# A change to a kernel

A Trainium2 kernel in raw Bass. Each change is traced through the code before it is run; then its result is given, and at the end why.

## The inputs

From the reference program:

~~~python
D_MODEL = 2048
BATCH = 1
SEQ = 256
DEPTH = 1
CHUNK = 64
N_META = 16
Q_BLOCK = 128
N_BRANCH = 2
BRANCH_WIDTH = D_MODEL // 2
HD_A = 128
H_A = BRANCH_WIDTH // HD_A
KV_A = H_A // 2
ROT_A = HD_A // 4
H_IDX = D_MODEL // 128
D_IDX = 64
ROT_IDX = D_IDX // 4
TOPK_MAX = 256
DK_B = 128
H_B = BRANCH_WIDTH // DK_B
DV_B = BRANCH_WIDTH // H_B
ROPE_THETA = 500000.0
EPS = 1e-6
SPLIT_SIZES = (H_A * HD_A, KV_A * HD_A, KV_A * HD_A, BRANCH_WIDTH,
               H_IDX * D_IDX, D_IDX, H_IDX,
               H_B * DK_B, H_B * DK_B, H_B * DV_B, BRANCH_WIDTH,
               N_BRANCH * D_MODEL)
N_IN = sum(SPLIT_SIZES)
GRID_W = 64
HEAD_DIM = 128
N_Q_HEADS = 8
N_KV_HEADS = 2
Q_PER_KV = N_Q_HEADS // N_KV_HEADS
ATTN_W = N_Q_HEADS * HEAD_DIM
KV_W = N_KV_HEADS * HEAD_DIM
ROPE_THETA_2 = 10000.0
HYENA_W = D_MODEL - ATTN_W
HYENA_GROUPS = 8
HYENA_ORDER = 2
SHORT_TAPS = 3
FILTER_EMB = 33
FILTER_HIDDEN = 64
DECAY_TARGET = 1e-2
FAST_DECAY_PCT = 0.3
def setup_inputs(seed=0):
    out = dict(first_inputs(seed))
    for name, value in second_inputs(seed + 1).items():
        if name != "x":
            out[name + "_2"] = value
    return out
def setup_inputs(seed=0):
    import zlib
    import numpy as np
    out = dict(_drawn_inputs(seed))
    spreads = {}
    factors = {'hgrn_lb_logits': 8.0,
     'norm_g': 3.246,
     'q_norm_g': 8.0,
     'k_norm_g': 8.0,
     'idx_k_norm_g': 5.973,
     'hgrn_out_norm_g': 17.35,
     'b_gate_2': 64.0,
     'hy_conv_b_2': 52.792,
     'flt_b1_2': 64.0,
     'flt_b2_2': 64.0,
     'flt_b3_2': 64.0,
     'flt_freq_2': 64.0,
     'q_norm_g_2': 37.091,
     'k_norm_g_2': 28.661,
     'mix_norm_g_2': 2.901,
     'flt_w1_2': 8.0,
     'flt_w2_2': 8.0,
     'flt_w3_2': 8.0,
     'flt_w4_2': 8.0,
     'ffn_norm_g_2': 8.0}
    for name, (base, spread) in spreads.items():
        noise = np.random.default_rng([zlib.crc32(name.encode()), seed]).standard_normal(out[name].shape)
        drawn = base * np.exp(spread * noise) if base else spread * noise
        out[name] = __import__('jax').numpy.asarray(drawn.astype(out[name].dtype))
    for name, factor in factors.items():
        out[name] = (out[name] * factor).astype(out[name].dtype)
    return out
~~~

## The kernel

This version passes the check below. Parts that the changes do not touch are left out, as marked.

~~~python
import math
from contextlib import ExitStack
import numpy as np
import concourse.bass as bass
from concourse import mybir
F32 = mybir.dt.float32
F32R = mybir.dt.float32r
I32 = mybir.dt.int32
ALU = mybir.AluOpType
ACT = mybir.ActivationFunctionType
AX_X = mybir.AxisListType.X
P = 128
D = 2048
T = 256
NT = T // P
META = 16
TM = META + T
KT = D // P
W = 512
EPS = 1e-6
BW = D // 2
BKT = BW // P
HA, KVA, HD = 8, 4, 128
HI, DI = 16, 64
TOPK = 64
CHUNK = 64
# ... lines 27 to 33 stand in the diff
HQ2, HKV2 = 8, 2
U_W = 3 * BW
PROJ2_W = U_W + BW + 2 * HKV2 * HD
FEATS, HID = 33, 64
# ... lines 38 to 45 left out
def hybrid_layers(nc, a, out):
    ctx = ExitStack()
    with ctx:
        base = 4224
        spot = [base]
        def at(name, shape, dt, offset):
            return nc.alloc_sbuf_tensor_at(name, shape, dt, offset=offset)
        def place(name, shape, dt=F32):
            t = at(name, shape, dt, spot[0])
            spot[0] += -(-4 * int(np.prod(shape[1:])) // 32) * 32
            return t
        raw = place("raw", [P, 4, 4, W])
# ... lines 58 to 60 left out
        h_hi = place("h_hi", [P, KT, TM], F32R)
        h_lo = place("h_lo", [P, KT, TM], F32R)
        x1_at = spot[0]
        x1 = place("x1", [P, NT, D])
        ident = place("ident", [P, P])
        vec_a = place("vec_a", [P, 96])
# ... lines 67 to 69 left out
        g_k = place("g_k", [P, HD])
        g_i = place("g_i", [P, DI])
        g_o = place("g_o", [P, HD])
        g_q2 = place("g_q2", [P, HD])
# ... lines 74 to 81 stand in the diff
        ones = place("ones", [P, 1])
        ms = place("ms", [P, 16])
        rt = place("rt", [P, 16])
        rs = place("rs", [P, 16])
# ... lines 86 to 96 left out
        KB = 1024
        y0 = d0 + 56 * KB
        assert y0 + 32 * KB <= nc.sbuf_usable_end, (y0 + 32 * KB, nc.sbuf_usable_end)
        y_hi = at("y_hi", [P, 2, BKT, T], F32R, y0)
        y_lo = at("y_lo", [P, 2, BKT, T], F32R, y0 + 16 * KB)
# ... lines 102 to 107 stand in the diff
        xm = at("xm", [META, D], F32, d0 + 16 * KB)
        junk = at("junk", [P, D], F32, d0 + 32 * KB)
# ... lines 110 to 113 left out
        sq = at("sq", [P, W], F32, d0)
# ... lines 115 to 120 left out
        qb = at("qb", [P, NT, BW], F32, d0 + 46 * KB)
        qa = at("qa", [P, NT, HA * HD], F32, d0 + 22 * KB)
        oa = at("oa", [P, NT, HA * HD], F32, d0 + 22 * KB)
        ka = at("ka", [P, NT, KVA * HD], F32, d0 + 38 * KB)
# ... lines 125 to 134 stand in the diff
        qit = at("qit", [P, HI // 2, T], F32, a0 + 14 * KB)
        kit = at("kit", [P, TM], F32, a0 + 22 * KB)
        wi = at("wi", [P, NT, HI], F32, a0 + 24 * KB + 512)
# ... lines 138 to 163 left out
        f_arg = at("f_arg", [P, P], F32, d0)
# ... lines 165 to 167 left out
        f_h = at("f_h", [P, P], F32, d0 + 2048)
        f_w2 = at("f_w2", [P, P], F32, d0 + 2560)
        f_w3 = at("f_w3", [P, P], F32, d0 + 3072)
        f_w4 = at("f_w4", [P, 2 * BW], F32, d0 + 4 * KB)
# ... lines 172 to 206 left out
        ps = [ctx.enter_context(nc.psum_tensor(f"ps{i}", [P, W], F32)) for i in range(8)]
        def sem(name):
            return ctx.enter_context(nc.semaphore(name))
# ... lines 210 to 218 left out
        kw_done = sem("kw_done")
        kw_lo_kept = sem("kw_lo_kept")
# ... lines 221 to 227 stand in the diff
        split_hi = sem("split_hi")
        split_lo = sem("split_lo")
        half_done = sem("half_done")
        chunk_kept = sem("chunk_kept")
        vec_turned = sem("vec_turned")
# ... lines 233 to 239 left out
        h_lo_kept = sem("h_lo_kept")
# ... lines 241 to 261 left out
        idx_prod = sem("idx_prod")
        idx_relu = sem("idx_relu")
# ... lines 264 to 309 left out
        f_out = sem("f_out")
        f_taps = sem("f_taps")
        f_banks = sem("f_banks")
# ... lines 313 to 345 left out
        w_in, w_branch, w_out = a["w_in"][0], a["w_branch"][0], a["w_out"][0]
        CHUNKS = [(C_QI, W, 0), (C_QI + W, W, 0), (C_QA, W, 0), (C_QA + W, W, 0),
# ... lines 348 to 350 left out
        CHUNK_OF = {c[0]: n for n, c in enumerate(CHUNKS)}
# ... lines 352 to 365 left out
        N_PROJ = Q_P1
# ... lines 367 to 382 stand in the diff
        QT_BANK = [5, 5, 5, 2]
        KA_AT = 8 * CHUNK_OF[C_KA] + KEEP + 2
# ... lines 385 to 403 left out
        TAPS_AT = [8 * Q_OUT1 + 4, 8 * Q_OUT1 + 7]
# ... lines 405 to 407 left out
        OUT_BANK, SPEC_BANK = [2, 5, 6, 7], [5, 6, 7]
# ... lines 409 to 428 left out
        def turned_operand(e):
            def part(w):
# ... lines 431 to 434 left out
        def unit_heads_before(u):
            return sum(len(heads) for _b, heads in IDX_UNITS[:u])
        def tile_rows(w, r0, rows, cols):
            return w[r0:r0 + rows, cols].rearrange("(k p) n -> p k n", p=P)
# ... lines 439 to 445 stand in the diff
                if not first:
                    sp.wait_ge(split_lo, 8 * q + 2 * s - 6)
                dst = raw[:, s, :, 0:width]
                if len(src.shape) == 2:
                    dst = dst.rearrange("p k n -> p (k n)")
                sp.dma_start(dst, src).then_inc(raw_in[s], 16)
            def load_cols(q, w, cols, width=W, first=False):
                for s in range(4):
                    load_unit(q, s, tile_rows(w, s * W, W, cols), width, first)
            def load_branches(q, w0, w1, cols):
                for s in range(4):
                    load_unit(q, s, tile_rows((w0, w1)[s // 2], (s % 2) * W, W, cols))
# ... lines 458 to 468 stand in the diff
            for q, (c0, width, _m) in enumerate(CHUNKS):
                if q:
                    load_cols(q, w_in, slice(c0, c0 + width), width)
# ... lines 472 to 476 left out
            sp.wait_ge(sg_used, 4)
            sp.dma_start(x1[:, :, :], a["x"][0].rearrange("(b p) d -> p b d", p=P)).then_inc(x1_in, 16)
            for j in range(4):
                load_cols(Q_OUT1 + j, w_out, slice(j * W, (j + 1) * W))
            def load_gates(c):
                if c >= 2:
                    sp.wait_ge(gate_biased, c - 1)
# ... lines 484 to 507 left out
            for j in range(4):
                for b in range(NT):
                    sp.wait_ge(final_ready, NT * j + b + 1)
                    sp.dma_start(out[b * P:(b + 1) * P, j * W:(j + 1) * W],
                                 x1[:, b, j * W:(j + 1) * W]).then_inc(out_sem, 16)
            sp.wait_ge(out_sem, 16 * 4 * NT)
        @block.gpsimd
        def _(pool):
            steps = [0]
            def link(ins, before=0):
                steps[0] += 1
                ins.then_inc(gp_step, 1)
                pool.wait_ge(gp_step, before + steps[0])
            const_loads = [
# ... lines 522 to 524 left out
                (stage_a[64:72, :], a["hy_bias_2"].rearrange("o (k p) -> (o k) p", p=P)),
                (stage_a[72:96, :], a["hy_conv_b_2"].rearrange("o (k p) -> (o k) p", p=P)),
# ... lines 527 to 534 stand in the diff
                (g_i[:, :], a["idx_k_norm_g"].broadcast_to([P, DI])),
                (g_o[:, :], a["hgrn_out_norm_g"].broadcast_to([P, HD])),
                (g_q2[:, :], a["q_norm_g_2"].broadcast_to([P, HD])),
                (g_k2[:, :], a["k_norm_g_2"].broadcast_to([P, HD])),
            ]
            for half in range(2):
                lo, hi = HID * half, HID * half + HID
                const_loads.append((stage_c[0:FEATS, lo:hi], a["flt_w1_2"][0]))
                for i, n in enumerate(("flt_b1_2", "flt_b2_2", "flt_b3_2", "flt_freq_2")):
# ... lines 544 to 550 stand in the diff
            pool.wait_ge(vec_kept, 4)
            link(pool.tensor_copy(w1_hi[:, 0:FEATS], vec_c[:, 0:FEATS]))
            link(pool.tensor_tensor(w1_lo[:, :], vec_c[:, 0:FEATS], w1_hi[:, 0:FEATS].bitcast(F32), ALU.subtract))
            first = steps[0]
            per_group = 3 + 3 * 17
            with pool.Fori(0, FEATS // 3) as g:
# ... lines 557 to 566 left out
                for k in range(3):
                    zw, zh, zl = (zf[:, k, i, :] for i in range(3))
                    ww, wh, wl = (w1g[:, i, k:k + 1].broadcast_to([P, P]) for i in range(3))
                    prod, rest, part, total, shift, lost, lost2 = (gp[n][:, :] for n in names)
# ... lines 571 to 581 left out
            pool.memset(gp["part"][:, :], 0.0).then_inc(feat_ready, 1)
        @block.scalar
# ... lines 584 to 590 stand in the diff
                ins.then_inc(act_step, 1)
                act.wait_ge(act_step, steps[0])
            def split_half(q, h, width=W, first=False):
                if first and h == 0:
                    act.wait_ge(raw_first, 16)
                elif h % 2 == 0 or (first and h == 1):
                    act.wait_ge(raw_in[h // 2], 16 * q + 16)
                if not (first and h < 4):
                    act.wait_ge(half_done, 8 * q + h - 3)
                act.activation(w_hi[:, h % 4, :, 0:width], raw[:, h // 2, 2 * (h % 2):2 * (h % 2) + 2, 0:width],
                               ACT.Copy).then_inc(split_hi, 1)
            n_roots = [0]
            def root(*shape):
                n_roots[0] += 1
                act.wait_ge(norm_ms, n_roots[0])
# ... lines 606 to 612 stand in the diff
            def keep_turned_hi(g):
                for e in range(4):
                    for w, (at_slot, bank) in enumerate(TURNS[e]):
                        if g == at_slot + 2:
# ... lines 617 to 620 left out
                            else:
                                for x in range(2):
                                    c = 16 * (1 + e // 2) + 2 * w + x
                                    ins = act.activation(dst[:, x, :], ps[bank][:, x * T:(x + 1) * T], ACT.Copy,
                                                         scale=vec_a[:, c:c + 1])
# ... lines 626 to 686 left out
            def attention_step(g):
# ... lines 688 to 731 left out
                for b in range(NT):
                    if g == ZA_AT + 2 * b:
                        act.wait_ge(chunk_kept, CHUNK_OF[C_ZA + W] + 1)
                        act.wait_ge(idx_prod, len(IDX_UNITS))
                        if b:
                            act.wait_ge(za_sig, 2 * b)
                        act.activation(silu_a[:, :], z[:, b, 0:BW], ACT.Sigmoid).then_inc(za_sig, 1)
                    if g == ZB_AT + 2 * b:
                        act.wait_ge(chunk_kept, CHUNK_OF[C_ZB + W] + 1)
# ... lines 741 to 743 left out
                        act.activation(silu_a[:, :], z[:, b, BW:D], ACT.Sigmoid).then_inc(zb_sig, 1)
            def hgrn_step(g, half):
                e = g - HG_AT[half]
                if e in (2, 4):
                    for i in (e - 2, e - 1):
# ... lines 749 to 754 left out
                        act.activation(forget[:, i, :], ps[6 + i % 2][:, 0:TM], ACT.Sigmoid).then_inc(fq_sig, 1)
# ... lines 756 to 774 left out
                    keep_bank(state[:, :, :].rearrange("p h n -> p (h n)"), 6).then_inc(st_kept, 1)
            def branch_step(g):
# ... lines 777 to 782 stand in the diff
                if g == KW_AT + 3:
                    act.wait_ge(kw_done, 1)
                    act.activation(kwt[:, :], ps[2][0:DI + HI, 0:TM], ACT.Copy).then_inc(kw_copied, 1)
# ... lines 786 to 793 stand in the diff
                                   accum_out=ms[0:p, i:i + 1]).then_inc(sumsq, 1)
# ... lines 795 to 797 left out
                if g == KWT_AT + 2:
# ... lines 799 to 812 stand in the diff
                for half in range(2):
                    hgrn_step(g, half)
            def keep_y_hi(g):
                for i, (at_slot, bank) in enumerate(YT):
# ... lines 817 to 830 left out
            def filter_step(g):
# ... lines 832 to 837 left out
                for half in range(2):
                    if g == FW_AT + 3 + 3 * half:
                        act.dma_start(f_w4[HID * half:HID * half + HID, :], a["flt_w4_2"][0]).then_inc(late_in, 16)
                    if g == FW_AT + 12 + 3 * half:
                        act.dma_start(decay[:, half, :], a["c_decay"][half * P:(half + 1) * P, :]).then_inc(late_in, 16)
                for i in range(3):
                    if g == SIN_AT[i]:
                        act.wait_ge(f_arg_ready, i + 1)
                        act.activation(f_h[:, :], f_r[:, :], ACT.Sin).then_inc(f_sin, 1)
# ... lines 847 to 855 left out
                if 0 <= i < 8:
                    act.wait_ge(f_spec, i + 1)
                    act.activation(filt[:, i % 2, i // 2, :], ps[SPEC_BANK[i % 3]][:, :],
                                   ACT.Copy).then_inc(f_done, 1)
# ... lines 860 to 1027 left out
        def _(dve):
            steps = [0]
            def link(ins):
                steps[0] += 1
                ins.then_inc(dve_step, 1)
                dve.wait_ge(dve_step, steps[0])
            def split_half(q, h, width=W):
                dve.wait_ge(split_hi, 8 * q + h + 1)
                dve.tensor_tensor(w_lo[:, h % 4, :, 0:width], raw[:, h // 2, 2 * (h % 2):2 * (h % 2) + 2, 0:width],
                                  w_hi[:, h % 4, :, 0:width].bitcast(F32), ALU.subtract).then_inc(split_lo, 1)
# ... lines 1038 to 1066 left out
            def stat_step(g):
                for n in range(2):
                    if g == STAT2_AT[n] + 1:
                        dve.wait_ge(sumsq, 5 + 2 * n)
# ... lines 1071 to 1084 stand in the diff
                scr = sq[0:p, 0:groups * d].rearrange("p (g d) -> p g d", d=d)
                link(dve.tensor_tensor(scr, x, x, ALU.mult))
                link(dve.tensor_reduce(ms[0:p, 0:groups], scr, AX_X, ALU.add))
                rstd(p, groups, d)
                link(dve.tensor_tensor(x, x, rs[0:p, 0:groups].unsqueeze(2).broadcast_to([p, groups, d]), ALU.mult))
                link(dve.tensor_tensor(x, x, gain[0:p, :].unsqueeze(1).broadcast_to([p, groups, d]), ALU.mult))
            def rotate(x1_, x2_, cos, sin, tmp, done=None):
                dve.tensor_tensor(tmp[0], x1_, cos, ALU.mult)
                dve.tensor_tensor(tmp[1], x2_, sin, ALU.mult)
                dve.tensor_tensor(tmp[2], x2_, cos, ALU.mult)
                link(dve.tensor_tensor(tmp[3], x1_, sin, ALU.mult))
                dve.tensor_tensor(x1_, tmp[0], tmp[1], ALU.subtract)
                ins = dve.tensor_tensor(x2_, tmp[2], tmp[3], ALU.add)
                if done is None:
                    link(ins)
                else:
                    ins.then_inc(done[0], 1)
                    dve.wait_ge(done[0], done[1])
            def rotate_heads(x, p, groups, half, tab, done=None):
                tmp = [sq[0:p, i * groups * half:(i + 1) * groups * half].rearrange("p (g d) -> p g d", d=half)
                       for i in range(4)]
                cos, sin = (tab[:, i, :].unsqueeze(1).broadcast_to([p, groups, half]) for i in range(2))
                rotate(x[:, :, 0:half], x[:, :, half:2 * half], cos, sin, tmp, done)
# ... lines 1108 to 1114 left out
                                                   ALU.mult, ALU.mult)
                link(ins)
# ... lines 1117 to 1145 stand in the diff
                            ins = dve.tensor_copy(qit[:, x:x + 2, :].rearrange("p h t -> p (h t)"), ps[6 + p][:, :])
                        ins.then_inc(qi_kept, 1)
                    for b in range(NT):
                        if g == QA_AT[i] + b:
# ... lines 1150 to 1166 left out
            def select_step(g):
                u = g - IDX_AT - 2
                if 0 <= u < len(IDX_UNITS):
                    b, heads = IDX_UNITS[u]
                    nk = TM - P if b == 0 else TM
                    dve.wait_ge(idx_relu, u + 1)
# ... lines 1173 to 1182 left out
                for b in range(NT):
                    nk = TM - P if b == 0 else TM
# ... lines 1185 to 1187 left out
                    if slot == 0:
                        dve.wait_ge(idx_acc, HI * (b + 1))
# ... lines 1190 to 1235 left out
            def hgrn_step(g, half):
# ... lines 1237 to 1290 left out
                if e == 0:
                    dve.tensor_tensor(klm[:, :, :], hkey[:, :, 0:META], back[:, :, 0:META], ALU.mult)
                    dve.tensor_tensor(kl[:, :, :], hkey[:, :, META:TM], back[:, :, META:TM], ALU.mult)
                    dve.tensor_tensor(ql[:, :, :], hq[:, :, :], forget[:, :, META:TM], ALU.mult).then_inc(kd_ready, 1)
# ... lines 1295 to 1307 left out
                if e == 9:
                    dve.wait_ge(squared, (3 + half + 1) * NT)
                    rstd(P, 8, HD)
                    for c in range(NT):
                        for i in range(4):
                            cols = slice((h0 + i) * HD, (h0 + i + 1) * HD)
                            zz = z[:, c, BW + (h0 + i) * HD:BW + (h0 + i + 1) * HD]
                            ins = dve.scalar_tensor_tensor(zz, qb[:, c, cols], rs[:, 4 * c + i:4 * c + i + 1], zz,
                                                           ALU.mult, ALU.mult)
                    ins.then_inc(y_ready, 1)
            def branch_step(g):
# ... lines 1319 to 1324 stand in the diff
                                      ALU.subtract).then_inc(kw_lo_kept, 1)
                if g == VEC_AT + 2:
                    for i, (bank, dst, first, n) in enumerate(((5, vec_a, KT, 96), (6, vec_b, 0, 72), (7, vec_c, 0, 37))):
# ... lines 1328 to 1332 left out
                if g == LB_AT:
# ... lines 1334 to 1336 left out
                    dve.tensor_tensor(lb[:, 2, :], vec_a[:, 56:64], lb[:, 0, :], ALU.subtract).then_inc(lb_diff, 1)
# ... lines 1338 to 1347 left out
            def keep_y_lo(g):
                for i, (at_slot, bank) in enumerate(YT):
                    if g == at_slot + 2:
                        dve.wait_ge(y_hi_kept, i + 1)
                        part = slice(2 * (i % 4), 2 * (i % 4) + 2)
                        dve.tensor_tensor(y_lo[:, i // 4, part, :].rearrange("p k t -> p (k t)"), ps[bank][:, :],
                                          y_hi[:, i // 4, part, :].rearrange("p k t -> p (k t)").bitcast(F32),
                                          ALU.subtract).then_inc(y_lo_kept, 1)
# ... lines 1356 to 1372 left out
            def residual(q0, j, n):
                dve.wait_ge(half_done, 8 * (q0 + j) + 8)
                for b in range(NT):
                    cols = x1[:, b, j * W:(j + 1) * W]
                    ins = dve.tensor_tensor(cols, cols, ps[3 * (n % 2) + b][:, :], ALU.add)
                ins.then_inc(x1_ready, 1)
            def sine_args(src, i):
# ... lines 1380 to 1392 left out
                dve.tensor_tensor(f_h[:, :], f_h[:, :], f_m[:, :], ALU.mult).then_inc(f_h_ready, 1)
                dve.wait_ge(f_h_ready, i + 1)
            def filter_step(g):
# ... lines 1396 to 1399 left out
                for i in range(3):
                    if g == SIN_AT[i]:
                        if i == 0:
                            dve.wait_ge(feat_ready, 1)
# ... lines 1404 to 1424 stand in the diff
                    dve.wait_ge(f_abs, 4)
# ... lines 1426 to 1428 left out
                if g == SUM_AT + 4:
                    dve.tensor_tensor(taps[:, 1, :, :], taps[:, 0, :, :], taps[:, 1, :, :], ALU.subtract).then_inc(f_ready, 1)
# ... lines 1431 to 1461 left out
            def rotate2(x, n_heads, b, done):
                for r in range(2):
                    n_t = n_heads * 32
                    tmp = [sq2[:, j * n_t:(j + 1) * n_t].rearrange("p (g d) -> p g d", d=32) for j in range(4)]
# ... lines 1466 to 1667 left out
        def _(pe):
# ... lines 1669 to 1702 left out
            def x1_tile(k, i):
                cols = slice(i * P, (i + 1) * P)
                return x1t[:, k // 4, 0, k % 4, cols], x1t[:, k // 4, 1, k % 4, cols]
            def chunk(q, halves, left, dsts, width=W, step=None, new=None, fresh=False):
                n = 2 * len(halves)
                for x, h in enumerate(halves):
# ... lines 1709 to 1712 left out
                    if isinstance(q, int) and q == 0:
                        pe.wait_ge(h_lo_kept, 2 * h + 2)
# ... lines 1715 to 1725 left out
            def h_tile(k, i):
                cols = slice(0, META) if i == 2 else slice(META + i * P, META + (i + 1) * P)
                return h_hi[:, k, cols], h_lo[:, k, cols]
            def warm(n):
# ... lines 1730 to 1747 stand in the diff
            for k in range(4):
                turn_h(k)
            warm(2)
# ... lines 1751 to 1763 stand in the diff
                        for i in range(4):
                            for b in range(NT):
                                c = (i % 2) * T + b * P
                                ins = pe.transpose(ps[6 + i // 2][:, c:c + P],
# ... lines 1768 to 1786 stand in the diff
                        if p:
                            pe.wait_ge(q_kept, p)
                        if QT_BANK[p] == 2:
                            pe.wait_ge(chunk_kept, CHUNK_OF[C_KA] + 1)
# ... lines 1791 to 1796 left out
                for h, at_slot in enumerate(KT_AT):
                    if g == at_slot:
# ... lines 1799 to 1802 left out
                        elif h < 3:
                            pe.wait_ge(idx_relu, len(IDX_UNITS))
# ... lines 1805 to 1812 left out
                if r == 0 and 0 <= i < NT * HA:
                    b, h = i // HA, i % HA
                    cols = slice((h // 2) * HD, (h // 2) * HD + HD)
# ... lines 1816 to 1831 left out
                if r == 0 and 0 <= i < NT * HA:
                    b, h = i // HA, i % HA
                    nk = TM - P if b == 0 else TM
# ... lines 1835 to 1842 left out
            def hgrn_step(g, half):
# ... lines 1844 to 1872 left out
                if e == 6 or (e >= 7 and (e - 7) % pitch == 0 and lev <= LEVELS):
# ... lines 1874 to 1877 left out
                    for c in range(NT):
                        if lev:
                            pe.wait_ge(level_kept, 2 * (L0 + lev - 1) + c + 1)
                        for i in range(4):
                            cols = slice(c * P, (c + 1) * P)
# ... lines 1883 to 1897 left out
                if e == 2:
                    pe.wait_ge(chunk_kept, CHUNK_OF[C_IB + half * W] + 1)
# ... lines 1900 to 1915 left out
            def y_step(g):
                for i, (at_slot, bank) in enumerate(YT):
                    if g == at_slot:
# ... lines 1919 to 1924 left out
                        if i in (4, 5):
                            pe.wait_ge(chunk_kept, N_PROJ)
# ... lines 1927 to 1935 left out
            def branch_step(g):
                y_step(g)
# ... lines 1938 to 1945 stand in the diff
                    ins.then_inc(kw_done, 1)
                if g == KWT_AT:
# ... lines 1948 to 1950 left out
                    for i in range(3):
                        cols = slice(0, META) if i == 2 else slice(META + i * P, META + (i + 1) * P)
# ... lines 1953 to 1955 left out
                if g == VEC_AT:
                    pe.wait_ge(consts_in, 16 * N_CONSTS)
                    for bank, src, n in ((5, stage_a, 96), (6, stage_b, 72), (7, stage_c, 37)):
                        pe.transpose(ps[bank][:, 0:n], src[:, :], ident[0:n, 0:n]).then_inc(vec_turned, 1)
# ... lines 1960 to 1962 left out
            for n, (c0, width, m) in enumerate(CHUNKS):
                if n >= 2:
                    pe.wait_ge(chunk_kept, n - 1)
# ... lines 1966 to 1976 left out
            def filter_step(g):
                for i, w in ((1, f_w2), (2, f_w3)):
                    if g == SIN_AT[i - 1] + 1:
# ... lines 1980 to 1996 stand in the diff
                    for i in range(BKT):
                        for b in range(NT):
                            ins = pe.matmul(ps[2][:, i:i + 1], absd[:, 0, b, i * P:(i + 1) * P], ones[:, :],
# ... lines 2000 to 2002 left out
                if 0 <= i < 8:
# ... lines 2004 to 2006 left out
                    part, m, c = i // 4, (i // 2) % 2, i % 2
                    cols = slice(c * W, (c + 1) * W)
# ... lines 2009 to 2013 left out
            def branches(q, n, first=False, step=None):
                for i in range(2):
# ... lines 2016 to 2018 left out
                    def y_tile(k, b):
                        cols = slice(b * P, (b + 1) * P)
# ... lines 2021 to 2240 left out
    at = np.arange(T, dtype=f)
# ... lines 2242 to 2281 left out
~~~

## The check

Each version is built for the chip and then run in the instruction-level simulator with its race detector on. The run must end, and the outputs must be finite and agree with the reference within bounds. A version can fail by a data race, a semaphore race, a deadlock, NaN or inf, wrong values, a read of memory that it has not written, or a refusal by the build. The simulator fills memory that was never written with NaN and refuses most reads of bytes that still belong to an earlier tile.

## Change 1, to the kernel above

~~~diff
--- before.py
+++ after.py
@@ -27,7 +27,7 @@
 ROT_A, ROT_I = HD // 4, DI // 4
 THETA_1, THETA_2 = 500000.0, 10000.0
 HB = 8
-N_FIRST, N_CONSTS = 3, 28
+N_FIRST, N_CONSTS = 2, 28
 LEVELS = 7
 C_QA, C_KA, C_VA, C_ZA, C_QI, C_KI = 0, 1024, 1536, 2048, 3072, 4096
 C_WI, C_QB, C_FB, C_IB, C_ZB, C_GATES = 4160, 4176, 5200, 6224, 7248, 8272
@@ -74,8 +74,7 @@
         g_k2 = place("g_k2", [P, HD])
         rope_a = place("rope_a", [P, NT, 2, ROT_A // 2])
         rope_am = place("rope_am", [META, 2, ROT_A // 2])
-        rope_i = place("rope_i", [P, NT, 2, ROT_I // 2])
-        rope_im = place("rope_im", [META, 2, ROT_I // 2])
+        rope_i = place("rope_i", [P, NT + 1, 2, ROT_I // 2])
         rope_2 = place("rope_2", [P, NT, 2, 2, 32])
         masks_at = spot[0]
         masks = place("masks", [P, LEVELS + 1, P], I32)
@@ -102,6 +101,7 @@
         kw_raw = at("kw_raw", [P, KT, DI + HI], F32, y0)
         kw_hi = at("kw_hi", [P, KT, DI + HI], F32R, y0 + 5 * KB)
         kw_lo = at("kw_lo", [P, KT, DI + HI], F32R, y0 + 10 * KB)
+        mg = at("mg", [P, KT, META], F32, y0 + 20 * KB)
         kwt = at("kwt", [DI + HI, TM], F32, y0 + 15 * KB)
         sqj = at("sqj", [P, P], F32, y0 + 31 * KB + 512)
         xt = at("xt", [P, NT, D], F32, d0)
@@ -125,10 +125,8 @@
         kam = at("kam", [META, KVA * HD], F32, d0 + 54 * KB)
         qi = at("qi", [P, NT, HI * DI], F32, d0 + 46 * KB)
         k0 = x1_at + 13 * KB
-        kiw = at("kiw", [P, NT, DI + HI], F32, k0)
-        kim = at("kim", [META, DI + HI], F32, k0 + 640)
-        ki2 = at("ki2", [P, NT, 2, DI], F32, k0 + 960)
-        ki2m = at("ki2m", [META, 2, DI], F32, k0 + 1984)
+        kiw = at("kiw", [P, NT + 1, DI + HI], F32, k0)
+        ki2 = at("ki2", [P, NT + 1, 2, DI], F32, k0 + 960)
         a0 = y0
         qt = at("qt", [P, HA, T], F32, a0)
         kt = at("kt", [P, KVA, TM], F32, a0 + 8 * KB)
@@ -221,7 +219,12 @@
         kw_hi_kept = sem("kw_hi_kept")
         kw_in = sem("kw_in")
         first_in = sem("first_in")
-        x_in = [sem(f"x_in{c}") for c in range(4)]
+        x_in = [sem(f"x_in{c}") for c in range(2)]
+        meta_in = sem("meta_in")
+        meta_turned = sem("meta_turned")
+        meta_scaled = sem("meta_scaled")
+        meta_hi_kept = sem("meta_hi_kept")
+        meta_lo_kept = sem("meta_lo_kept")
         raw_first = sem("raw_first")
         warm_ready = sem("warm_ready")
         raw_in = [sem(f"raw_in{s}") for s in range(4)]
@@ -367,16 +370,17 @@
         KEEP = 10
         LB_AT = 12
         VEC_AT = 8
+        META_AT = 6
         SQUARE_AT = [5, 7, 9]
         STAT_AT = 10
         KW_AT = 9
         KWT_AT = KW_AT + 4
         KI_AT = KWT_AT + 3
         KIT_AT = KI_AT + 4
-        QI_AT = [14, 8 * CHUNK_OF[C_QI + W] + KEEP + 1]
+        QI_AT = [13, 8 * CHUNK_OF[C_QI + W] + KEEP + 1]
         H_BANK = [2 + k % 6 for k in range(KT)]
-        IDX_AT = QI_AT[1] + 5
-        IDX_UNITS = [(0, list(range(e + 6 * u, min(e + 6 * u + 6, HI), 2))) for e in range(2) for u in range(3)] \
+        IDX_AT = QI_AT[1] + 7
+        IDX_UNITS = [(0, list(range(e + 6 * u, min(e + 6 * u + 6, HI), 2))) for u in range(3) for e in range(2)] \
             + [(1, [h]) for h in range(HI)]
         QA_AT = [8 * CHUNK_OF[C_QA + i * W] + KEEP + 2 for i in range(2)]
         QT_AT = [QA_AT[0] + 3, QA_AT[0] + 5, QA_AT[1] + 3, QA_AT[1] + 7]
@@ -439,7 +443,7 @@
         @block.sync
         def _(sp):
             def load_x(c):
-                cols = slice(c * W, (c + 1) * W)
+                cols = slice(c * BW, (c + 1) * BW)
                 for b in range(NT):
                     sp.dma_start(xt[:, b, cols], a["x"][0][b * P:(b + 1) * P, cols]).then_inc(x_in[c], 16)
             def load_unit(q, s, src, width=W, first=False):
@@ -458,11 +462,9 @@
             first_cols = slice(CHUNKS[0][0], CHUNKS[0][0] + W)
             load_x(0)
             sp.dma_start(raw[:, 0, 0:2, :], tile_rows(w_in, 0, 2 * P, first_cols)).then_inc(raw_first, 16)
+            sp.dma_start(raw[:, 0, 2:4, :], tile_rows(w_in, 2 * P, 2 * P, first_cols)).then_inc(raw_in[0], 16)
+            load_unit(0, 1, tile_rows(w_in, W, W, first_cols), first=True)
             load_x(1)
-            sp.dma_start(raw[:, 0, 2:4, :], tile_rows(w_in, 2 * P, 2 * P, first_cols)).then_inc(raw_in[0], 16)
-            load_x(2)
-            load_unit(0, 1, tile_rows(w_in, W, W, first_cols), first=True)
-            load_x(3)
             for s in (2, 3):
                 load_unit(0, s, tile_rows(w_in, s * W, W, first_cols), first=True)
             sp.dma_start(kw_raw[:, :, :], tile_rows(w_in, 0, D, slice(C_KI, C_KI + DI + HI))).then_inc(kw_in, 16)
@@ -527,8 +529,8 @@
                 (stage_b[:, :], a["hy_conv_w_2"][0].rearrange("o (k p) -> (o k) p", p=P)),
                 (rope_a[:, :, :, :], a["c_rope_a"][META:TM].rearrange("(b p) c n -> p b c n", p=P)),
                 (rope_am[:, :, :], a["c_rope_a"][0:META]),
-                (rope_i[:, :, :, :], a["c_rope_i"][META:TM].rearrange("(b p) c n -> p b c n", p=P)),
-                (rope_im[:, :, :], a["c_rope_i"][0:META]),
+                (rope_i[:, 0:NT, :, :], a["c_rope_i"][META:TM].rearrange("(b p) c n -> p b c n", p=P)),
+                (rope_i[:, NT, :, :], a["c_rope_i"][0:P]),
                 (rope_2[:, :, :, :, :], a["c_rope_2"].rearrange("(b p) c r n -> p b c r n", p=P)),
                 (g_q[:, :], a["q_norm_g"].broadcast_to([P, HD])),
                 (g_k[:, :], a["k_norm_g"].broadcast_to([P, HD])),
@@ -544,7 +546,7 @@
                     const_loads.append((stage_c[FEATS + i:FEATS + i + 1, lo:hi], a[n]))
             const_loads.append((masks[:, :, :], a["c_masks"]))
             assert len(const_loads) == N_CONSTS
-            pool.wait_ge(x_in[1], 16 * NT)
+            pool.wait_ge(x_in[0], 16 * NT)
             for dst, src in const_loads:
                 pool.dma_start(dst, src).then_inc(consts_in, 16)
             link(pool.memset(feat_sum[:, :], 0.0))
@@ -584,7 +586,7 @@
         def _(act):
             act.dma_start(ident[:, :], a["c_ident"]).then_inc(first_in, 16)
             act.dma_start(stage_a[0:16, :], a["norm_g"].rearrange("o (k p) -> (o k) p", p=P)).then_inc(first_in, 16)
-            act.dma_start(xm[:, :], a["meta_tokens"]).then_inc(first_in, 16)
+            act.dma_start(xm[:, :], a["meta_tokens"]).then_inc(meta_in, 16)
             steps = [0]
             def link(ins):
                 steps[0] += 1
@@ -606,7 +608,7 @@
                 act.activation(rt[0:shape[0], 0:shape[1]], ms[0:shape[0], 0:shape[1]], ACT.Sqrt).then_inc(norm_rt, 1)
             def keep_h_hi(k):
                 act.wait_ge(h_turned, k + 1)
-                act.activation(h_hi[:, k, :], ps[H_BANK[k]][:, 0:TM], ACT.Copy, scale=vec_a[:, k:k + 1]
+                act.activation(h_hi[:, k, META:TM], ps[H_BANK[k]][:, 0:T], ACT.Copy, scale=vec_a[:, k:k + 1]
                                ).then_inc(h_hi_kept, 1)
             for k in range(4):
                 keep_h_hi(k)
@@ -777,6 +779,9 @@
                 if 2 <= g < KT // 2:
                     for k in (2 * g, 2 * g + 1):
                         keep_h_hi(k)
+                if g == META_AT + 2:
+                    act.wait_ge(meta_scaled, 1)
+                    act.activation(h_hi[:, :, 0:META], mg[:, :, :], ACT.Copy).then_inc(meta_hi_kept, 1)
                 if g == KW_AT - 2:
                     act.wait_ge(kw_in, 16)
                     act.activation(kw_hi[:, :, :], kw_raw[:, :, :], ACT.Copy).then_inc(kw_hi_kept, 1)
@@ -786,8 +791,9 @@
                 if g in SQUARE_AT:
                     i = SQUARE_AT.index(g)
                     if i == 0:
-                        for c in range(4):
+                        for c in range(2):
                             act.wait_ge(x_in[c], 16 * NT)
+                        act.wait_ge(meta_in, 16)
                         act.wait_ge(stats_clear, 1)
                     p = P if i < NT else META
                     act.activation(junk[0:p, :], xt[:, i, :] if i < NT else xm[:, :], ACT.Square,
@@ -799,14 +805,14 @@
                     act.wait_ge(kw_turned, 1)
                     for i in range(3):
                         p = META if i == 2 else P
-                        ins = act.activation(kim[:, :] if i == 2 else kiw[:, i, :], ps[5][0:p, i * (DI + HI):(i + 1) * (DI + HI)],
+                        ins = act.activation(kiw[0:p, i, :], ps[5][0:p, i * (DI + HI):(i + 1) * (DI + HI)],
                                              ACT.Copy, scale=rx[0:p, i:i + 1])
                     ins.then_inc(kw_kept, 1)
                 if g == LB_AT:
                     act.wait_ge(lb_diff, 1)
                     act.activation(lb[:, 1:3, :], lb[:, 1:3, :], ACT.Exp).then_inc(lb_exp, 1)
                 attention_step(g)
-                for at, n in ((KI_AT, (P, 2)), (KI_AT + 1, (META, 1)), (QA_AT[0], (P, 8)), (QA_AT[1], (P, 8)),
+                for at, n in ((KI_AT, (P, 3)), (QA_AT[0], (P, 8)), (QA_AT[1], (P, 8)),
                               (KA_AT, (P, 12))):
                     if g == at:
                         root(*n)
@@ -1071,14 +1077,15 @@
                         rstd(P, 2, D, keep=True)
             dve.memset(junk[:, 0:W], 0.0).then_inc(warm_ready, 1)
             link(dve.memset(ones[:, :], 1.0))
+            link(dve.memset(kiw[:, NT, :], 0.0))
             dve.memset(ms[:, :], 0.0).then_inc(stats_clear, 1)
             dve.wait_ge(vec_turned, 1)
             dve.tensor_copy(vec_a[:, 0:KT], ps[2][:, 0:KT]).then_inc(vec_kept, 1)
             dve.wait_ge(vec_kept, 1)
             def keep_h_lo(k):
                 dve.wait_ge(h_hi_kept, k + 1)
-                dve.scalar_tensor_tensor(h_lo[:, k, :], ps[H_BANK[k]][:, 0:TM], vec_a[:, k:k + 1],
-                                         h_hi[:, k, :].bitcast(F32), ALU.mult, ALU.subtract).then_inc(h_lo_kept, 1)
+                dve.scalar_tensor_tensor(h_lo[:, k, META:TM], ps[H_BANK[k]][:, 0:T], vec_a[:, k:k + 1],
+                                         h_hi[:, k, META:TM].bitcast(F32), ALU.mult, ALU.subtract).then_inc(h_lo_kept, 1)
             for k in range(4):
                 keep_h_lo(k)
             def head_norm(x, p, groups, d, gain):
@@ -1117,29 +1124,28 @@
             def norm_step(g):
                 if g == KI_AT:
                     dve.wait_ge(kw_kept, 1)
-                    head_norm(kiw[:, :, 0:DI], P, 2, DI, g_i)
+                    head_norm(kiw[:, :, 0:DI], P, NT + 1, DI, g_i)
                 if g == KI_AT + 1:
-                    head_norm(kim[:, 0:DI].unsqueeze(1), META, 1, DI, g_i)
+                    half = ROT_I // 2
+                    tmp = [sq[:, i * 3 * half:(i + 1) * 3 * half].rearrange("p (g d) -> p g d", d=half)
+                           for i in range(4)]
+                    rotate(kiw[:, :, 0:half], kiw[:, :, half:2 * half], rope_i[:, :, 0, :], rope_i[:, :, 1, :], tmp)
                 if g == KI_AT + 2:
-                    for b in range(NT):
-                        rotate_heads(kiw[:, b:b + 1, 0:DI], P, 1, ROT_I // 2, rope_i[:, b])
-                    rotate_heads(kim[:, 0:DI].unsqueeze(1), META, 1, ROT_I // 2, rope_im)
                     for i in range(2):
                         dve.tensor_copy(ki2[:, :, i, :], kiw[:, :, 0:DI])
-                        dve.tensor_copy(ki2m[:, i, :], kim[:, 0:DI])
-                    dve.tensor_scalar(wi[:, :, :], kiw[:, :, DI:DI + HI], HI ** -0.5 * DI ** -0.5, None,
+                    dve.tensor_scalar(wi[:, :, :], kiw[:, 0:NT, DI:DI + HI], HI ** -0.5 * DI ** -0.5, None,
                                       ALU.mult).then_inc(ki_ready, 1)
                     dve.wait_ge(ki_ready, 1)
                 if g == KIT_AT + 2:
                     dve.wait_ge(ki_turned, 1)
                     dve.tensor_copy(kit[:, :], ps[2][:, 0:TM]).then_inc(ki_kept, 1)
                 for i in range(2):
-                    if g == QI_AT[i]:
-                        dve.wait_ge(chunk_kept, CHUNK_OF[C_QI + i * W] + 1)
-                        for b in range(NT):
+                    for b in range(NT):
+                        if g == QI_AT[i] + b:
+                            dve.wait_ge(chunk_kept, CHUNK_OF[C_QI + i * W] + 1)
                             rotate_heads(qi_h[:, b, 8 * i:8 * i + 8, :], P, 8, ROT_I // 2, rope_i[:, b],
                                          (qi_ready, NT * i + b + 1))
-                    if g == QI_AT[i] + 4:
+                    if g == QI_AT[i] + 5:
                         dve.wait_ge(qi_turned, i + 1)
                         for p in range(2):
                             x = 4 * i + 2 * p
@@ -1319,6 +1325,15 @@
                 if 2 <= g < KT // 2:
                     for k in (2 * g, 2 * g + 1):
                         keep_h_lo(k)
+                if g == META_AT + 2:
+                    dve.wait_ge(meta_turned, 1)
+                    dve.tensor_tensor(mg[:, :, :], ps[6][:, 0:KT * META].rearrange("p (k t) -> p k t", t=META),
+                                      vec_a[:, 0:KT].unsqueeze(2).broadcast_to([P, KT, META]),
+                                      ALU.mult).then_inc(meta_scaled, 1)
+                if g == META_AT + 3:
+                    dve.wait_ge(meta_hi_kept, 1)
+                    dve.tensor_tensor(h_lo[:, :, 0:META], mg[:, :, :], h_hi[:, :, 0:META].bitcast(F32),
+                                      ALU.subtract).then_inc(meta_lo_kept, 1)
                 if g == KW_AT - 2:
                     dve.wait_ge(kw_hi_kept, 1)
                     dve.tensor_tensor(kw_lo[:, :, :], kw_raw[:, :, :], kw_hi[:, :, :].bitcast(F32),
@@ -1404,21 +1419,21 @@
                         else:
                             dve.wait_ge(f_prod, i)
                         sine_args(ps[3 * i - 3][:, 0:P] if i else feat_sum[:, :], i)
-                for half in range(2):
-                    for c in range(2):
-                        if g == TAPS_AT[half] + 2 + c:
+                for c in range(2):
+                    for half in range(2):
+                        if g == TAPS_AT[c] + 2 + half:
                             dve.wait_ge(late_in, 16 * 4)
                             dve.wait_ge(turn_done, 8)
+                            dve.wait_ge(f_out, 4 * c + 4)
                             for part in range(2):
-                                i = 4 * half + 2 * part + c
-                                dve.wait_ge(f_out, 4 * half + 4)
                                 ins = dve.tensor_tensor(taps[:, part, half, c * W:(c + 1) * W],
-                                                        ps[OUT_BANK[i % 4]][:, :],
+                                                        ps[OUT_BANK[2 * half + part]][:, :],
                                                         decay[:, half, c * W:(c + 1) * W], ALU.mult)
                             link(ins)
+                            if half and c == 0:
+                                dve.tensor_copy(f_arg[:, 0:1], ones[:, :]).then_inc(f_banks, 1)
                             if half == 0 and c:
                                 link(dve.memset(taps[0:1, 1, 0, :], 0.0))
-                                dve.tensor_copy(f_arg[:, 0:1], ones[:, :]).then_inc(f_banks, 1)
                             if half and c:
                                 dve.tensor_copy(f_n[:, 0:1], ones[:, :]).then_inc(f_taps, 1)
                 if g == SUM_AT:
@@ -1730,18 +1745,16 @@
                 for _ in range(n):
                     pe.matmul(ps[0][:, :], junk[:, 0:P], junk[:, 0:W], start=True, stop=True)
             def turn_h(k):
-                if k % 4 == 0:
-                    pe.wait_ge(x_in[k // 4], 16 * NT)
+                if k % 8 == 0:
+                    pe.wait_ge(x_in[k // 8], 16 * NT)
                 if k >= 6:
                     pe.wait_ge(h_lo_kept, k - 6 + 1)
                 bank = ps[H_BANK[k]]
-                pe.transpose(bank[:, 0:META], xm[:, k * P:(k + 1) * P], ident[0:META, 0:META])
                 for b in range(NT):
-                    ins = pe.transpose(bank[:, META + b * P:META + (b + 1) * P], xt[:, b, k * P:(k + 1) * P],
-                                       ident[:, :])
+                    ins = pe.transpose(bank[:, b * P:(b + 1) * P], xt[:, b, k * P:(k + 1) * P], ident[:, :])
                 ins.then_inc(h_turned, 1)
             pe.wait_ge(warm_ready, 1)
-            warm(2)
+            warm(4)
             pe.wait_ge(first_in, 16 * N_FIRST)
             pe.transpose(ps[2][:, 0:KT], stage_a[0:KT, :], ident[0:KT, 0:KT]).then_inc(vec_turned, 1)
             pe.wait_ge(vec_kept, 1)
@@ -1751,13 +1764,14 @@
             def attention_step(g):
                 if g == KIT_AT:
                     pe.wait_ge(ki_ready, 1)
-                    pe.transpose(ps[2][:, 0:META], ki2m[:, :, :].rearrange("p c d -> p (c d)"), ident[0:META, 0:META])
+                    pe.transpose(ps[2][:, 0:META], ki2[0:META, NT, :, :].rearrange("p c d -> p (c d)"),
+                                 ident[0:META, 0:META])
                     for b in range(NT):
                         ins = pe.transpose(ps[2][:, META + b * P:META + (b + 1) * P],
                                            ki2[:, b, :, :].rearrange("p c d -> p (c d)"), ident[:, :])
                     ins.then_inc(ki_turned, 1)
                 for x in range(2):
-                    if g == QI_AT[x] + 1:
+                    if g == QI_AT[x] + 2:
                         pe.wait_ge(qi_ready, NT * x + NT)
                         if x:
                             pe.wait_ge(qi_kept, 1)
@@ -1768,19 +1782,22 @@
                                                    qi[:, b, (4 * x + i) * P:(4 * x + i + 1) * P], ident[:, :])
                         ins.then_inc(qi_turned, 1)
                 u = g - IDX_AT
-                if 0 <= u < len(IDX_UNITS):
+                if 0 <= u < len(IDX_UNITS) and u % 2 == 0:
                     b, heads = IDX_UNITS[u]
                     nk = TM - P if b == 0 else TM
                     if u == 0:
                         pe.wait_ge(qi_kept, 2)
                         pe.wait_ge(ki_kept, 1)
-                    if u >= 2:
-                        pe.wait_ge(idx_relu, u - 1)
-                    for x, h in enumerate(heads):
-                        rows = slice((h % 2) * DI, (h % 2) * DI + DI)
-                        ins = pe.matmul(ps[6 + u % 2][:, x * nk:(x + 1) * nk], qit[rows, h // 2, b * P:(b + 1) * P],
-                                        kit[rows, 0:nk], start=True, stop=True)
-                    ins.then_inc(idx_prod, 1)
+                    else:
+                        pe.wait_ge(idx_relu, u)
+                    for x in range(len(heads)):
+                        for e in range(2):
+                            h = IDX_UNITS[u + e][1][x]
+                            rows = slice(e * DI, e * DI + DI)
+                            ins = pe.matmul(ps[6 + e][:, x * nk:(x + 1) * nk], qit[rows, h // 2, b * P:(b + 1) * P],
+                                            kit[rows, 0:nk], start=True, stop=True)
+                            if x == len(heads) - 1:
+                                ins.then_inc(idx_prod, 1)
                 for p, at_slot in enumerate(QT_AT):
                     if g == at_slot:
                         pe.wait_ge(q_ready, 2 * (p // 2) + 2)
@@ -1938,8 +1955,16 @@
                 if g < KT // 2 - 2:
                     for k in (2 * g + 4, 2 * g + 5):
                         turn_h(k)
+                if g == META_AT:
+                    pe.wait_ge(meta_in, 16)
+                    pe.wait_ge(h_lo_kept, KT - 3)
+                    for k in range(KT):
+                        ins = pe.transpose(ps[6][:, k * META:(k + 1) * META], xm[:, k * P:(k + 1) * P],
+                                           ident[0:META, 0:META])
+                    ins.then_inc(meta_turned, 1)
                 if g == KW_AT:
                     pe.wait_ge(kw_lo_kept, 1)
+                    pe.wait_ge(meta_lo_kept, 1)
                     for k in range(KT):
                         ins = product(ps[2][0:DI + HI, 0:TM], (kw_hi[:, k, :], kw_lo[:, k, :]), h_hi[:, k, :],
                                       h_lo[:, k, :], k == 0, k == KT - 1)
@@ -1980,17 +2005,19 @@
                         pe.wait_ge(fw_in, 16 * 4)
                         pe.wait_ge(f_h_ready, i)
                         pe.matmul(ps[3 * i - 3][:, 0:P], w[:, :], f_h[:, :], start=True, stop=True).then_inc(f_prod, 1)
-                for half in range(2):
-                    if g == TAPS_AT[half]:
+                for c in range(2):
+                    if g == TAPS_AT[c]:
                         pe.wait_ge(f_h_ready, 3)
                         pe.wait_ge(late_in, 16 * 4)
                         pe.wait_ge(br_kept, 4)
-                        if half:
+                        if c:
                             pe.wait_ge(f_banks, 1)
-                        rows = slice(HID * half, HID * half + HID)
-                        for i in range(4):
-                            pe.matmul(ps[OUT_BANK[i]][:, :], f_h[rows, :], f_w4[rows, i * W:(i + 1) * W],
-                                      start=True, stop=True).then_inc(f_out, 1)
+                        for part in range(2):
+                            i = 2 * part + c
+                            for half in range(2):
+                                rows = slice(HID * half, HID * half + HID)
+                                pe.matmul(ps[OUT_BANK[2 * half + part]][:, :], f_h[rows, :],
+                                          f_w4[rows, i * W:(i + 1) * W], start=True, stop=True).then_inc(f_out, 1)
                 if g == SPEC_AT - 1:
                     pe.wait_ge(f_ready, 2)
                     pe.wait_ge(f_taps, 1)
~~~

### Trace

1. Hunks in order.
- N_FIRST drops to 2.
- `rope_i` gains a third row and absorbs `rope_im`. `mg` is new at y0+20 KB. `kiw` and `ki2` absorb the meta tiles.
- `x_in` has two semaphores, and five meta semaphores are new.
- META_AT=6, QI_AT[0]=13, IDX_AT gains 2, and IDX_UNITS is reordered.
- The sync loads are reordered.
- The rope const loads and the pool's x wait change.
- ACT: `keep_h_hi` keeps only META:TM, a meta keep runs at slot 8, and the roots are merged.
- DVE: a `kiw` memset is added, the norm and rotate are merged, qi rotates over two slots, meta scaling runs at slots 8 and 9, and the taps swap halves with columns.
- PE: `turn_h` drops meta, warm is 4, index matmuls are issued in pairs, meta transposes go to ps[6] at slot 6, slot 9 waits `meta_lo_kept`, and the taps are regrouped.

2. Space. `rope_i` is 3·2·8·4 = 192 B, against 128+64 before. `kiw` is 3·80·4 = 960 B, so `ki2` starts exactly at its end. `ki2` takes 1536 B and ends at k0+2496, where `ki2m` ended. `mg` is 1 KB at y0+20 KB, `kwt` ends near y0+16.1 KB, and `kw_lo` ends at y0+15 KB. Nothing printed overlaps.

3. First loads. `first_in` receives ident and `stage_a`, which is 32 = 16*N_FIRST. `xm` signals `meta_in`, waited by PE at slot 6 and by ACT before the first square. Each `x_in[c]` receives two DMAs and every waiter asks for 32. `turn_h` waits at k=0 and k=8, matching 1024 columns per load. The full count means the data landed.

4. Are rows 16 to 127 of `kiw[:, 2]` written before the three-group norm? `link(dve.memset(kiw[:, NT, :], 0.0))` clears them. `stats_clear` follows and ACT waits for it at slot 5, before its copy at slot 15. The unused rows then give zero mean square plus whatever eps the rstd adds; that rstd body is left out. `rope_i[:, NT]` is loaded with P rows, so rotation reads written bytes. The shapes are [P,3,8] with temporaries of 24 columns. One rstd pairs with one root (P, 3). This closes.

5. Slots for qi. Rotation runs at 13 and 14, PE at 15, DVE keep at 18. The second half runs at 19, 20, 21 and 24, with indexing at 26. PE at 21 waits `qi_kept` 1, and at 26 waits 2. Banks 6 and 7 are ordered by those.

6. Index units. The order is (0,2,4), (1,3,5), (6,8,10), (7,9,11), (12,14), (13,15), then single heads for b=1. Both members of each pair have equal lengths, and parity e matches `rows`. Bank 6 holds at most 3·144 = 432 columns. Pair u waits `idx_relu` u, so both banks of the preceding pair have been read. The increments come in order, e=0 then e=1, and matmuls complete in program order. The relu step is left out.

7. Filter taps. PE writes `OUT_BANK[2*half+part]` with weight columns 2*part+c, and DVE reads the same bank into `taps[:, part, half, c]`. `f_banks` fires after half 1 of c=0, following a linked multiply, so all four banks are free before c=1. The row 0 memset comes after both c writes of half 0. The hidden abs step is not guessed.

8. h and meta banks. H_BANK is 2+k%6, so bank 6 holds k=4 and k=10. PE slot 6 waits `h_lo_kept` 13, so k=10 has been read. Could that wait deadlock? Half 6 of chunk 0 already needs `h_lo_kept` 14, so 13 asks for nothing stronger. Chunk 0 has m=0 and needs no meta columns by its entry. `meta_lo_kept` gates slot 9.

9. Does the wait at slot 9 lock? DVE slot 9 waits `meta_hi_kept` from ACT slot 8, which waits `meta_scaled` from DVE slot 8, which waits `meta_turned` from PE slot 6. The chain is acyclic on the printed lines.

10. How long must ps[6] hold the meta transposes? PE writes `ps[6][:, k * META:(k + 1) * META]`, columns 0 to 255, at slot 6. DVE reads them at META_AT+2 = 8 in `dve.tensor_tensor(mg[:, :, :], ps[6][:, 0:KT * META]...` and then signals `meta_scaled`. The only printed waiter on `meta_scaled` is ACT. PE waits only `meta_lo_kept`, at KW_AT = 9.

11. What does PE do in between? VEC_AT is 8. There PE runs `pe.wait_ge(consts_in, 16 * N_CONSTS)` and then `pe.transpose(ps[bank][:, 0:n], src[:, :], ...)` over `(5, stage_a, 96), (6, stage_b, 72), (7, stage_c, 37)`. The second transpose overwrites columns 0 to 71 of ps[6]. These are the meta values of k = 0 to 3 and half of k = 4. Those lines are printed without a gap, and no wait on `meta_scaled` stands among them.

12. Does another wait close it? `consts_in` comes from DMAs the pool issues after `x_in[0]`, so it carries nothing from DVE. Chunk 0's last half needs `h_lo_kept` 16, whose last increment is the keep at DVE slot 7, before the meta read. The split waits for slot 8 could cover it only if DVE runs its steps before its split in a slot and PE takes the half's wait before its step. Those loop lines are left out. Before the change bank 6 had no such need, since k=10 was kept long before slot 8.

13. Consequence. A PE write and a DVE read of one bank and its quadrants have no printed order. The Trainium skill's PSUM page says such accesses must be guarded by semaphore per bank and quadrant, and that the hardware does not arbitrate. If PE wins, `mg` takes constants instead of meta tokens. The wait value 13 is what bank 2 would need (k=12), and bank 2 is next written at slot 9, behind `meta_lo_kept`. Bank 6 has no matching protection at slot 8.

14. Weighing. The remaining printed changes close, apart from hidden relu, abs and loop lines. The unguarded reuse of ps[6] at slot 8 is the strongest fault, and the detector would likely report it before any value is compared. A hidden ordering through the splits is the remaining route to a pass. The forecast is a data race on PSUM bank 6.

Verdict before the run: it fails with a data race (chance of passing: 32 in 100).

### Result

The version failed with a data race.

~~~text
PsumBankConflict: PSUM bank conflict (core 0): PE WRITE(ps6) and the earlier DVE READ(ps6) both use PSUM bank 6, partitions 0-31, and nothing orders them: the earlier instruction is DVE instruction #32 and engine PE is only synchronized with DVE instructions through #31.
Prior Instruction I-3599 : DVE TensorTensor wait:S[meta_turned]>=1 out=[dt.float32@mg_89_set:[[256, 128], [1, 256]]] in=[dt.float32@ps6_set:[[512, 128], [1, 256]], dt.float32@vec_a_56_set:[[96, 128], [1, 16], [0, 16]]] op=AluOpType.mult  update:S[meta_scaled]++1
Current Instruction I-6870 :  PE Matmult out=[dt.float32@ps6_set:[[512, 128], [1, 72]]] in=[dt.float32@ident_55_set:[[128, 72], [1, 72]], dt.float32@stage_b_96_set:[[128, 72], [1, 128]]] start_tensor_calc=True stop_tensor_calc=True is_transpose=True tile_size=(128, 128) tile_position=(0, 0)  update:S[vec_turned]++1
~~~

## Trying a fix

Steps 10 to 13 already found this fault. The DVE read I-3599 is the `mg` multiply on `ps6` at slot 8, and the PE write I-6870 is the transpose of `stage_b` at `VEC_AT`. PE knows DVE through #31 and the read is #32, so PE needs a wait on `meta_scaled`.

~~~diff
--- before.py
+++ after.py
@@ -1981,4 +1981,5 @@
                 if g == VEC_AT:
                     pe.wait_ge(consts_in, 16 * N_CONSTS)
+                    pe.wait_ge(meta_scaled, 1)
                     for bank, src, n in ((5, stage_a, 96), (6, stage_b, 72), (7, stage_c, 37)):
                         pe.transpose(ps[bank][:, 0:n], src[:, :], ident[0:n, 0:n]).then_inc(vec_turned, 1)
~~~

`meta_scaled` rises when the DVE multiply has finished reading bank 6, so the transposes at slot 8 follow that read. The multiply needs `meta_turned` from PE slot 6, so no cycle shows in printed lines. Banks 5 and 7 were read earlier. A hidden DVE wait on PE's slot 8 could deadlock, though that is unlikely. The larger risk is a second fault in left-out lines, such as the early `kiw` memset in the `x1` area. Chance of passing: 76 in 100.

The patched version passed the check.

The run confirms that the wait orders the bank 6 transpose behind the DVE read and brings no deadlock in the simulator; the patched version was not run on a chip. The patch cures the fault. It orders slightly more than it must: only the `stage_b` transpose needs the wait, but the bank 5 transpose before it waits too. The wait could stand just before the bank 6 transpose. The hunks were tested only together.

## Why change 1 failed

The deciding rule is that a write must be ordered after another engine's earlier read of the same bank and partitions. It is in the message and in the Trainium skill's PSUM page. Before the change, the last printed user of bank 6 ahead of slot 8 was k = 10, and the `h_lo_kept` waits of chunk 0 put PE behind that read. By that page a chip would be harmed if the accesses overlap: the hardware raises a collision and reads return wrong data. If PE went first, `mg` would take constants. Not run.

The trace in hindsight. The forecast was right. Steps 10 to 13 decided it. One sentence is false: step 2 says nothing printed overlaps, but `mg` (y0+20 to 21 KB) shares addresses with `qit` (a0+14 to 22 KB, with a0 = y0) and with `y_lo` (from y0+16 KB). The first printed write of `qit` comes at slot 18 and the last printed read of `mg` at slot 9, so the overlap is a reuse in time, and the patched version keeps it. Step 12 left open whether the left-out split and loop lines order PE behind the read; the message settles that they do not. The index, filter-tap, merged-norm and load-order changes stay in the patched version, so the checker found no fault in them. Steps 4, 6, 7 and 12 rested partly on left-out lines and said so.

To carry over. When a change parks new data in a shared PSUM bank for some slots, list every later write to that bank up to and including the first one after the read, and find for each a wait on an increment made by that read, by a later compute instruction or an explicit drain of its engine, or behind such a drain or a wait on one of these.
